# A change to a kernel

A Trainium2 kernel in raw Bass. Each change is traced through the code before it is run; then its result is given, and at the end why.

## The inputs

From the reference program:

~~~python
D_MODEL = 1024
BATCH = 1
SEQ = 512
DEPTH = 2
MLA_HEADS = 8
MLA_NOPE = 64
MLA_ROPE = 32
MLA_V = 64
MLA_Q_RANK = 256
MLA_KV_RANK = 128
ROPE_BASE = 10000.0
Q_BLOCK = 128
POS_MAX_OFFSET = 4096
MLSTM_HEADS = 4
MLSTM_DH = 64
MLSTM_CHUNK = 64
M_INIT = -1e30
SSD_HEADS = 4
SSD_HEADDIM = 64
SSD_GROUPS = 2
SSD_HPG = SSD_HEADS // SSD_GROUPS
SSD_STATE = 128
SSD_CONV = 5
SSD_CHUNK = 128
MLA_OUT = MLA_HEADS * MLA_V
MLSTM_W = MLSTM_HEADS * MLSTM_DH
SSD_INNER = SSD_HEADS * SSD_HEADDIM
MIX_WIDTH = MLA_OUT + MLSTM_W + SSD_INNER
SSD_CONV_DIM = SSD_INNER + 2 * SSD_GROUPS * SSD_STATE
IN_SIZES = (MLA_Q_RANK, MLA_KV_RANK, MLA_ROPE,
            MLSTM_W, MLSTM_W, MLSTM_W, MLSTM_W, 4 * MLSTM_HEADS,
            SSD_INNER, SSD_CONV_DIM, 2 * SSD_HEADS)
IN_WIDTH = sum(IN_SIZES)
N_GROUPS = 4
EXPERTS_PER_GROUP = 4
N_EXPERTS = N_GROUPS * EXPERTS_PER_GROUP
TOP_K = 2
D_EXPERT = 256
DEEPNORM_ALPHA = (2 * DEPTH) ** 0.25
DEEPNORM_BETA = (8 * DEPTH) ** -0.25
def setup_inputs(seed=0):
    out = dict(first_inputs(seed))
    for name, value in second_inputs(seed + 1).items():
        if name != "x":
            out[name + "_2"] = value
    return out
def setup_inputs(seed=0):
    import zlib
    import numpy as np
    out = dict(_drawn_inputs(seed))
    spreads = {}
    factors = {'mla_q_norm': 8.0,
     'mla_kv_norm': 8.0,
     'mlstm_norm': 6.533,
     'ssd_conv_b': 3.964,
     'ssd_d': 8.0,
     'ssd_norm': 4.462,
     'router_group_b': 5.733,
     'router_expert_b': 7.81}
    for name, (base, spread) in spreads.items():
        noise = np.random.default_rng([zlib.crc32(name.encode()), seed]).standard_normal(out[name].shape)
        drawn = base * np.exp(spread * noise) if base else spread * noise
        out[name] = __import__('jax').numpy.asarray(drawn.astype(out[name].dtype))
    for name, factor in factors.items():
        out[name] = (out[name] * factor).astype(out[name].dtype)
    return out
~~~

## The kernel

This version passes the check below. Parts that the changes do not touch are left out, as marked.

~~~python
from contextlib import ExitStack, contextmanager
import numpy as np
import concourse.bass as bass
from concourse import mybir
F32 = mybir.dt.float32
F32R = mybir.dt.float32r
I32 = mybir.dt.int32
ALU = mybir.AluOpType
ACT = mybir.ActivationFunctionType
AX = mybir.AxisListType.X
P = 128
S = 512
T = S // P
D = 1024
KD = D // P
DEPTH = 2
BANK = 512
NBANK = 8
MASKED = -1e30
# ... lines 20 to 48 left out
HD = 64
HALF = HD // 2
B_MQ, B_MK, B_MV, B_DQ, B_DK, B_DV, B_SQ, B_SK, B_SV, B_IQ, B_IK, B_IW, IN2 = np.cumsum(
    [0, 256, 256, 256, 512, 512, 512, 256, 256, 256, 512, 64, 8]).tolist()
IDX_H = 8
N_TOP = min(256, S // 4)
D_FF = 2816
FF_CH = D_FF // F_CH
V2_Q, V2_K, V2_L, V2_S = 0, 192, 384, 640
# ... lines 58 to 60 left out
class Env:
    def __init__(self, nc):
        self.nc, self.ctx, self.sems = nc, None, {}
    def sem(self, stage, name):
        key = f"{stage}_{name}"
        if key not in self.sems:
            self.sems[key] = self.ctx.enter_context(self.nc.semaphore(key))
        return self.sems[key]
# ... lines 69 to 76 left out
class Link:
    def __init__(self, eng, sem):
        self.eng, self.sem, self.n = eng, sem, 0
    def __call__(self, ins):
        ins.then_inc(self.sem, 1)
        self.n += 1
        self.eng.wait_ge(self.sem, self.n)
def per_tile(ap, width):
    return ap.unsqueeze(2).to_broadcast([ap.shape[0], ap.shape[1], width])
class WeightStream:
    RAW, SPLIT, UNIT = 3, 2, 2048
    def __init__(self, env, sources):
        self.nc, self.env, self.sources, self.sent = env.nc, env, sources, 0
        self.loaded = [env.sem("stream", f"loaded{s}") for s in range(self.RAW)]
        self.hi_ready, self.lo_ready = env.sem("stream", "hi_ready"), env.sem("stream", "lo_ready")
        self.used = env.sem("stream", "used")
# ... lines 93 to 95 left out
    def load(self, sp, upto):
        for u in range(self.sent, min(upto, len(self.sources))):
            if u >= self.RAW:
                sp.wait_ge(self.lo_ready, u - self.RAW + 1)
            sp.dma_start(self.views(u, self.env.raw[:, u % self.RAW]), self.sources[u]
                         ).then_inc(self.loaded[u % self.RAW], 16)
            self.sent = u + 1
    def split_hi(self, act, u):
        act.wait_ge(self.loaded[u % self.RAW], 16 * (u // self.RAW + 1))
        if u >= self.SPLIT:
            act.wait_ge(self.used, u - self.SPLIT + 1)
# ... lines 107 to 116 stand in the diff
        pe.wait_ge(self.lo_ready, u + 1)
        return self.views(u, self.env.w_hi[:, u % self.SPLIT]), self.views(u, self.env.w_lo[:, u % self.SPLIT])
def product(nc, out, a, b, start, stop, **more):
    nc.tensor.matmul(out, a[0], b[0], start=start, stop=False, **more)
    nc.tensor.matmul(out, a[0], b[1], start=False, stop=False, **more)
    return nc.tensor.matmul(out, a[1], b[0], start=False, stop=stop, **more)
# ... lines 123 to 128 left out
def transpose_stage(env, stage, jobs):
    nc, ps, ident = env.nc, env.ps, env.ident
    pairs = isinstance(jobs[0][1], tuple)
    turned = env.sem(stage, "turned")
    act_copied, dve_copied = env.sem(stage, "act_copied"), env.sem(stage, "dve_copied")
    with nc.Block() as block:
# ... lines 135 to 146 left out
        def bank(eng, i):
            srcs, dst, scale = jobs[i]
# ... lines 149 to 151 left out
        def _(act):
            for i in range(0, len(jobs), 1 if pairs else 2):
                src, dst, scale = bank(act, i)
                nc.scalar.activation(dst[0] if pairs else dst, src, ACT.Copy if scale is None else ACT.Identity,
                                     scale=1.0 if scale is None else scale).then_inc(act_copied, 1)
        @block.vector
        def _(dve):
            for i in range(0 if pairs else 1, len(jobs), 1 if pairs else 2):
                src, dst, scale = bank(dve, i)
                if pairs:
                    dve.wait_ge(act_copied, i + 1)
                    hi = dst[0].bitcast(F32)
                    if scale is None:
                        ins = nc.vector.tensor_tensor(dst[1], src, hi, ALU.subtract)
                    else:
                        ins = nc.vector.scalar_tensor_tensor(out=dst[1], in0=src, scalar=scale, in1=hi,
                                                             op0=ALU.mult, op1=ALU.subtract)
                elif scale is None:
                    ins = nc.vector.tensor_copy(dst, src)
                else:
                    ins = nc.vector.tensor_scalar(dst, src, scale, None, ALU.mult)
                ins.then_inc(dve_copied, 1)
def weight_units(weights, width=BANK, rows=4 * P):
    K, N = weights.shape
    return [weights[r:min(r + rows, K), c:min(c + width, N)].rearrange("(k p) w -> p k w", p=P)
            for c in range(0, N, width) for r in range(0, K, rows)]
def project_stage(env, stage, first, jobs, alpha_x=None, prefetch=0):
    nc, ps, stream = env.nc, env.ps, env.stream
    act_done, dve_done = env.sem(stage, "act_stored"), env.sem(stage, "dve_stored")
    ends, units = [], []
    for c, (lhs, parts, w, pieces) in enumerate(jobs):
        for n, ks in enumerate(parts):
            units.append((c, ks, n == 0, n == len(parts) - 1))
        ends.append(len(units) - 1)
    N = len(units)
# ... lines 187 to 190 left out
        def _(sp):
            stream.load(sp, first + N + prefetch)
# ... lines 193 to 238 left out
def attention_stage(env, stage, units, scale, prob=None, prob_t=None, prefetch=0):
    nc, ps, ident, causal = env.nc, env.ps, env.ident, env.causal
    N = len(units)
    scores_ready, max_ready = env.sem(stage, "scores_ready"), env.sem(stage, "max_ready")
    exp_done, turned = env.sem(stage, "exp_done"), env.sem(stage, "turned")
    turned_copied, out_ready = env.sem(stage, "turned_copied"), env.sem(stage, "out_ready")
    out_stored, step = env.sem(stage, "out_stored"), env.sem(stage, "vector_step")
# ... lines 246 to 249 left out
        top = local.enter_context(nc.sbuf_tensor(f"{stage}_top", [P, N], F32))
# ... lines 251 to 256 left out
            def _(sp):
                env.stream.load(sp, prefetch)
# ... lines 259 to 265 left out
                        nc.tensor.matmul(score_bank(i, u["nk"]), u["q"], u["k"], start=True, stop=True
                                         ).then_inc(scores_ready, 1)
# ... lines 268 to 300 left out
                            link(nc.vector.tensor_tensor(sc, sc, u["mask"], ALU.add))
# ... lines 302 to 334 left out
    gains_loaded, var_ready, root_ready, shift_ready, centred, times_g, step = (env.sem(stage, n) for n in names)
# ... lines 336 to 343 left out
            def _(sp):
                sp.dma_start(gb[:, :], gains.to_broadcast([P, 2 * D])).then_inc(gains_loaded, 16)
# ... lines 346 to 376 left out
            def _(pool):
                pool.wait_ge(gains_loaded, 16)
                for t in range(2):
                    pool.wait_ge(times_g, t + 1)
                    nc.gpsimd.tensor_tensor(x[:, t, :], x[:, t, :], gb[:, D:2 * D], ALU.add)
def ffn_stage(env, stage, first, xt, chunks, x, prefetch=0):
    nc, ps, stream = env.nc, env.ps, env.stream
# ... lines 384 to 389 left out
    N = first_down + len(downs)
# ... lines 391 to 400 left out
            def _(sp):
                stream.load(sp, first + N + prefetch)
# ... lines 403 to 471 left out
def by_head(ap, heads):
    return ap.rearrange("p (h c) -> p h c", h=heads)
def x_transposes(env, src, dst, scale=None):
    return [([src[:, t, k * P:(k + 1) * P] for t in range(T)], dst[:, k, :],
             None if scale is None else scale[:, k:k + 1]) for k in range(KD)]
def pair_transposes(src, pair, scale=None):
# ... lines 478 to 487 left out
    step = env.sem("rope_table", "vector_step")
# ... lines 489 to 494 left out
        half = local.enter_context(nc.sbuf_tensor("rope_half", [P, T, ROPE // 2], F32))
        with nc.Block() as block:
            @block.sync
            def _(sp):
                sp.dma_start(pos_i[:, :], positions.rearrange("a (t p) -> p (a t)", p=P),
                             allow_slow_non_contiguous=True).then_inc(pos_loaded, 16)
# ... lines 501 to 518 left out
            def _(act):
                act.wait_ge(reduced, 1)
                nc.scalar.activation(sin, ang[:, :, :], ACT.Sin).then_inc(sines, 1)
                nc.scalar.activation(half[:, :, :], ang[:, :, :], ACT.Sin, scale=0.5).then_inc(sines, 1)
# ... lines 523 to 533 left out
    squares, roots, step = (env.sem("latent_norm", n) for n in ("squares_summed", "roots", "vector_step"))
    parts = ((CQ, Q_RANK, V_Q, 0), (CKV, KV_RANK, V_KV, Q_RANK))
    with ExitStack() as local:
        ss = local.enter_context(nc.sbuf_tensor("latent_ss", [P, 2, T], F32))
# ... lines 538 to 556 left out
            def _(act):
                act.wait_ge(squares, 1)
                for n, (c, w, g, o) in enumerate(parts):
                    nc.scalar.activation(ss[:, n, :], ss[:, n, :], ACT.Sqrt, scale=1.0 / w, bias=env.eps6
                                         ).then_inc(roots, 1)
def mla_rope_stage(env, proj, qn, kn, cos, sin):
    nc = env.nc
    step = env.sem("mla_rope", "vector_step")
# ... lines 565 to 580 left out
    ready, exp_done, ln_done = (env.sem("gates", n) for n in ("abs_ready", "exp_done", "ln_done"))
    a_exp, step, pool_step = (env.sem("gates", n) for n in ("a_exp", "vector_step", "pool_step"))
# ... lines 583 to 622 left out
            def _(act):
                nc.scalar.activation(na[:, :], vec[:, V_AL:V_AL + 8], ACT.Exp).then_inc(a_exp, 1)
                act.wait_ge(ready, 1)
                nc.scalar.activation(e[:, :, :], e[:, :, :], ACT.Exp, scale=-1.0).then_inc(exp_done, 1)
                act.wait_ge(exp_done, 1)
                nc.scalar.activation(ln[:, :, :], e[:, :, :], ACT.Ln, bias=1.0).then_inc(ln_done, 1)
            @block.gpsimd
            def _(pool):
                for t in range(T):
                    nc.gpsimd.tensor_copy(vx[:, t, :, 0:ML_D],
                                          proj[:, t, MV:MV + ML_H * ML_D].rearrange("p (h c) -> p h c", h=ML_H))
                nc.gpsimd.memset(vx[:, :, :, ML_D:ML_D + 1], 1.0)
def scan_stage(env, gates, cols):
    nc, ps, ident = env.nc, env.ps, env.ident
    turned, copied, scanned, back = (env.sem("scan", n) for n in ("turned", "copied", "scanned", "turned_back"))
    step = env.sem("scan", "vector_step")
    R = slice(None, None, -1)
    with ExitStack() as local:
        def tile(name, rows):
            return local.enter_context(nc.sbuf_tensor(f"scan_{name}", [rows, S], F32))
# ... lines 643 to 683 left out
    step, ready = env.sem("conv", "vector_step"), env.sem("conv", "conv_ready")
# ... lines 685 to 699 left out
        def _(act):
            for c in range(CC):
                act.wait_ge(step, (CONV - 1) * CC + c + 1)
                nc.scalar.activation(conv_out[:, c, :], conv_out[:, c, :], ACT.Silu)
def decay_stage(env, units, cols):
    nc, ps, ident = env.nc, env.ps, env.ident
    N = len(units)
    names = ("products_ready", "row_ready", "gap_ready", "exp_done", "weighted", "masked", "out_ready",
             "out_stored", "vector_step")
    products_ready, row_ready, gap_ready, exp_done, weighted, masked, out_ready, out_stored, step = (
        env.sem("decay", n) for n in names)
# ... lines 711 to 797 left out
    units = []
    for h in range(ML_H):
        base, chunk = (h % 2) * ML_D, h // 2
# ... lines 801 to 836 left out
        def _(act):
            env.nc.scalar.activation(cols[:, :, 16:24], cols[:, :, 16:24], ACT.Exp, scale=-1.0)
# ... lines 839 to 841 left out
    step, variances, roots, sig, silu = (env.sem("mixer_end", n) for n in names)
# ... lines 843 to 848 left out
        ss = local.enter_context(nc.sbuf_tensor("end_ss", [P, T * GE], F32))
# ... lines 850 to 898 left out
    nc, ps = env.nc, env.ps
    names = ("weights_loaded", "logits_ready", "shifted", "exp_done", "groups_chosen", "ranked", "vector_step")
    loaded, logits_ready, shifted, exp_done, chosen, ranked, step = (env.sem("router", n) for n in names)
    with ExitStack() as local:
        def tile(name, *shape):
            return local.enter_context(nc.sbuf_tensor(f"router_{name}", [P, *shape], F32))
        wr = tile("w", KD, NR)
        lg, e, acc = tile("logits", T, NR), tile("e", T, GROUPS), tile("acc", T, PER_GROUP)
        top, eq, rem = tile("top", T, 1), tile("eq", T, 4), tile("rem", T, 1)
        most, more = tile("most", 1), tile("more", 1)
        first, second, gp, tmp = tile("first", T, 4), tile("second", T, 4), tile("gp", T, 1), tile("tmp", T, 4)
        with nc.Block() as block:
            @block.sync
            def _(sp):
                sp.dma_start(wr[:, :, :], router_w.rearrange("(k p) c -> p k c", p=P),
                             allow_slow_non_contiguous=True).then_inc(loaded, 16)
# ... lines 915 to 988 left out
            def _(act):
                for n in range(2):
                    act.wait_ge(shifted, n + 1)
                    nc.scalar.activation(e[:, :, :], e[:, :, :], ACT.Exp).then_inc(exp_done, 1)
# ... lines 993 to 997 left out
        def _(act):
            for t in range(T):
                nc.scalar.activation(xp[0][:, t, :], x[:, t, :], ACT.Copy).then_inc(hi, 1)
            for t in range(T):
                act.wait_ge(lo, t + 1)
                nc.scalar.activation(x[:, t, :], x[:, t, :], ACT.Copy, scale=ALPHA)
        @block.vector
        def _(dve):
            for t in range(T):
                dve.wait_ge(hi, t + 1)
                nc.vector.tensor_tensor(xp[1][:, t, :], x[:, t, :], xp[0][:, t, :].bitcast(F32), ALU.subtract
                                        ).then_inc(lo, 1)
def places_stage(env, oh, rank, take, put):
    nc, ps, ident = env.nc, env.ps, env.ident
    placed, turned = env.sem("places", "placed"), env.sem("places", "turned")
    step = env.sem("places", "vector_step")
    jobs = [(g, st) for g in range(GROUPS) for st in range(2)]
    with nc.Block() as block:
        @block.sync
        def _(sp):
            env.stream.load(sp, env.stream.RAW)
# ... lines 1019 to 1037 left out
        def _(act):
            for i, (g, st) in enumerate(jobs):
                w = min(P, SLOTS - st * P)
                act.wait_ge(turned, i + 1)
                nc.scalar.activation(put[0:w, g, st, :], ps[0:w, i, :], ACT.Copy)
def expert_units(at):
    units, kinds = [], []
# ... lines 1045 to 1052 left out
    nc, ps, stream = env.nc, env.ps, env.stream
# ... lines 1054 to 1056 left out
     out_hi, out_lo, scattered, added, pad_zero) = (env.sem("experts", n) for n in names)
    FC = F_CH // P
    E, N = PER_GROUP, len(kinds)
# ... lines 1060 to 1071 left out
            def _(sp):
                stream.load(sp, N)
            @block.gpsimd
            def _(pool):
                for h in hidden:
                    nc.gpsimd.memset(h[:, :, SLOTS:2 * P].bitcast(F32), 0.0).then_inc(pad_zero, 1)
# ... lines 1078 to 1232 left out
def chunks_of(pair, n=KD):
    return [(pair[0][:, k, :], pair[1][:, k, :]) for k in range(n)]
def first_mixers(env, l, dram, x, vec, convw, cos, sin):
    nc = env.nc
    at = layer_of(dram, l)
    KP = [range(0, 4), range(4, 8)]
    NIN = -(-IN1 // BANK)
    units = weight_units(at("w_in")) + weight_units(at("mla_w_uq"), width=4 * QK) + weight_units(at("mla_w_ukv"))
    first_uq, first_out = 2 * NIN, 2 * NIN + 4
    env.stream = WeightStream(env, units + weight_units(at("w_out")))
    with ExitStack() as mix:
        def tile(ctx, name, *shape):
            return ctx.enter_context(nc.sbuf_tensor(name, [P, *shape], F32))
        y = tile(mix, "y1", T, D)
        proj = tile(mix, "proj1", T, IN1)
# ... lines 1248 to 1291 left out
            xs = tile(rec, "xs", T, SSD_H * SSD_P)
# ... lines 1293 to 1318 left out
def first_experts(env, l, dram, x, vec):
    nc = env.nc
    at = layer_of(dram, l)
    layernorm_stage(env, "ln1", at("ln1"), x)
    with ExitStack() as local:
        def tile(name, *shape):
            return local.enter_context(nc.sbuf_tensor(name, [P, *shape], F32))
# ... lines 1326 to 1334 left out
        take = local.enter_context(nc.sbuf_tensor("take", [P, GROUPS, T, SLOTS], F32R))
        put = local.enter_context(nc.sbuf_tensor("put", [P, GROUPS, 2, S], F32R))
        units, kinds = expert_units(at)
        env.stream = WeightStream(env, units)
# ... lines 1339 to 1344 left out
def layer_of(dram, l):
    def at(name):
# ... lines 1347 to 1353 left out
def load_small_stage(env, stage, pairs, prefetch):
    nc = env.nc
    loaded = env.sem(stage, "loaded")
    with nc.Block() as block:
        @block.sync
        def _(sp):
            for dst, src in pairs:
                sp.dma_start(dst, src).then_inc(loaded, 16)
            env.stream.load(sp, prefetch)
            sp.wait_ge(loaded, 16 * len(pairs))
# ... lines 1364 to 1367 left out
        def _(pool):
            nc.gpsimd.memset(xc[:, :, 0:PAD], 0.0)
            nc.gpsimd.memset(xc[:, :, PAD + S:], 0.0)
def rms_stage(env, stage, x, out):
    nc = env.nc
    squares, roots, step = (env.sem(stage, n) for n in ("squares_summed", "roots", "vector_step"))
    with nc.sbuf_tensor(f"{stage}_ss", [P, T], F32) as ss:
        with nc.Block() as block:
            @block.scalar
            def _(act):
                for t in range(T):
                    nc.scalar.activation(out[:, t, :], x[:, t, :], ACT.Square, accum_out=ss[:, t:t + 1]
                                         ).then_inc(squares, 1)
                act.wait_ge(squares, T)
                nc.scalar.activation(ss[:, :], ss[:, :], ACT.Sqrt, scale=1.0 / D, bias=env.eps6).then_inc(roots, 1)
            @block.vector
            def _(dve):
                link = Link(dve, step)
                dve.wait_ge(roots, 1)
# ... lines 1387 to 1508 stand in the diff
    NH, W = 4, 128
    with ExitStack() as local:
        sq = local.enter_context(nc.sbuf_tensor("diff_sq", [P, NH * W], F32))
        ss = local.enter_context(nc.sbuf_tensor("diff_ss", [P, T * NH], F32))
        gain = local.enter_context(nc.sbuf_tensor("diff_gain", [P, W], F32))
        with nc.Block() as block:
            @block.vector
            def _(dve):
# ... lines 1517 to 1524 left out
                v.tensor_scalar(ss[:, :], ss[:, :], 1.0 / W, 1e-6, ALU.mult, ALU.add).then_inc(squares, 1)
                dve.wait_ge(roots, 1)
                link(v.reciprocal(ss[:, :], ss[:, :]))
                for t in range(T):
                    y = by_head(d1[:, t, :], NH)
                    link(v.tensor_tensor(y, y, per_tile(ss[:, t * NH:(t + 1) * NH], W), ALU.mult))
                    v.tensor_tensor(y, y, gain[:, :].unsqueeze(1).to_broadcast([P, NH, W]), ALU.mult)
            @block.scalar
            def _(act):
                act.wait_ge(squares, 1)
                nc.scalar.activation(ss[:, :], ss[:, :], ACT.Sqrt).then_inc(roots, 1)
def second_layer(env, l, dram, x):
# ... lines 1537 to 1546 stand in the diff
    env.stream = WeightStream(env, units + weight_units(w_down))
    with ExitStack() as local:
        def tile(ctx, name, *shape):
            return ctx.enter_context(nc.sbuf_tensor(name, [P, *shape], F32))
        vec2, gains = tile(local, "vec2", NV2), tile(local, "gains2", 2 * KD)
        env.lam_c = tile(local, "lam_c", 2)
        load_small_stage(env, "small2", [(vec2[:, :], at("vec2").to_broadcast([P, NV2])),
                                         (gains[:, :], at("gains2")),
                                         (env.lam_c[:, :], at("lam_init").to_broadcast([P, 2]))], env.stream.RAW)
        def normed_turned(ctx, stage, gain):
            ht = pair_tile(nc, ctx, f"{stage}_ht", KD, S)
            with nc.sbuf_tensor(f"{stage}_h", [P, T, D], F32) as h:
                rms_stage(env, f"{stage}_rms", x, h)
                transpose_stage(env, f"{stage}_t", pair_transposes(lambda t, k: h[:, t, k * P:(k + 1) * P], ht, gain))
# ... lines 1561 to 1588 stand in the diff
                units = []
                for name, nh, q0, k0 in (("moba", 4, 0, 2), ("diff", 8, 4, 8), ("dsa", 4, 12, 14)):
                    for h in range(nh):
                        for t in range(T):
                            nk = (t + 1) * P
                            u = dict(q=half(q0, h)[:, t * P:nk], k=half(k0, h)[:, 0:nk], nk=nk, mask="diag")
                            if name == "moba":
                                u["v"] = [proj[:, b, B_MV + h * HD:B_MV + (h + 1) * HD] for b in range(t + 1)]
                                u["dst"] = proj[:, t, B_MQ + h * HD:B_MQ + (h + 1) * HD]
                            elif name == "dsa":
# ... lines 1599 to 1605 stand in the diff
                                u["dst"] = second_of_pair[:, t, g] if h % 2 else proj[:, t, B_DQ:B_DQ + 512][:, g]
                            units.append(u)
                attention_stage(env, "attn2", units, HD ** -0.5, prefetch=first_out + 3)
            diff_end_stage(env, proj[:, :, B_DQ:B_DQ + 512], second_of_pair, vec2, lam[:, 0:1])
            yt = pair_tile(nc, mix, "y2t", KD, S)
            place = [B_MQ, B_MQ + P] + [B_DQ + c * P for c in range(4)] + [B_SQ, B_SQ + P]
            transpose_stage(env, "y2_t", pair_transposes(lambda t, k: proj[:, t, place[k]:place[k] + P], yt))
            jobs = [(chunks_of(yt), KP, BANK, [(lambda b: b, lambda t, n=n: x[:, t, n * BANK:(n + 1) * BANK])])
                    for n in range(2)]
            project_stage(env, "out2", first_out, jobs, alpha_x=1.0, prefetch=3)
        ht = normed_turned(local, "ffn", gains[:, KD:2 * KD])
        ffn_stage(env, "ffn", first_ffn, ht, FF_CH, x)
def build(nc, dram, out, debug=None):
    with ExitStack() as ctx:
        env = Env(nc)
        def tile(name, *shape):
            return ctx.enter_context(nc.sbuf_tensor(name, [P, *shape], F32))
        x = tile("x", T, D)
        env.raw = tile("weights_raw", WeightStream.RAW, WeightStream.UNIT)
        env.w_hi, env.w_lo = pair_tile(nc, ctx, "weights", WeightStream.SPLIT, WeightStream.UNIT)
        env.consts = tile("consts", NK)
        eps = tile("eps", 2)
        cos1, sin1 = tile("cos1", T, ROPE // 2), tile("sin1", T, ROPE // 2)
        env.ps = ctx.enter_context(nc.psum_tensor("ps", [P, NBANK, BANK], F32))
        env.ident = env.consts[:, K_ID:K_ID + P]
        env.keep_ge = env.consts[:, K_GE:K_GE + P]
        env.ones = env.consts[:, K_ONES:K_ONES + P]
        env.slot_numbers = env.consts[:, K_SLOT:K_SLOT + SLOTS]
        env.keep_le = env.consts[:, K_LE:K_LE + P]
        env.causal = env.consts[:, K_CAUSAL:K_CAUSAL + P]
        env.cos2 = env.consts[:, K_COS:K_COS + T * HALF].rearrange("p (t c) -> p t c", t=T)
        env.sin2 = env.consts[:, K_SIN:K_SIN + T * HALF].rearrange("p (t c) -> p t c", t=T)
        env.eps5, env.eps6 = eps[:, 0:1], eps[:, 1:2]
# ... lines 1639 to 1642 left out
            def _(sp):
                sp.dma_start(x[:, :, :], dram["x"].rearrange("a (t p) d -> p (a t) d", p=P)).then_inc(start_loaded, 16)
                sp.dma_start(env.consts[:, :], dram["consts"]).then_inc(start_loaded, 16)
                sp.wait_ge(start_loaded, 32)
            @block.vector
            def _(dve):
                nc.vector.memset(eps[:, 0:1], 1e-5)
                nc.vector.memset(eps[:, 1:2], 1e-6)
# ... lines 1651 to 1653 left out
        with env.semaphores(), nc.Fori(0, DEPTH) as l, ExitStack() as local:
            vec = local.enter_context(nc.sbuf_tensor("vec1", [P, NV1], F32))
            with nc.sbuf_tensor("convw", [P, CC, CONV + 1], F32) as convw:
# ... lines 1657 to 1665 left out
            def _(sp):
                sp.dma_start(out.rearrange("a (t p) d -> p (a t) d", p=P), x[:, :, :]).then_inc(saved, 16)
                sp.wait_ge(saved, 16)
# ... lines 1669 to 1719 left out
~~~

## The check

Each version is built for the chip and then run in the instruction-level simulator with its race detector on. The run must end, and the outputs must be finite and agree with the reference within bounds. A version can fail by a data race, a semaphore race, a deadlock, NaN or inf, wrong values, a read of memory that it has not written, or a refusal by the build. The simulator fills memory that was never written with NaN and refuses most reads of bytes that still belong to an earlier tile.

## Change 1, to the kernel above

~~~diff
--- before.py
+++ after.py
@@ -107,10 +107,10 @@
         n = int(np.prod(self.sources[u].shape[1:]))
         self.nc.scalar.activation(self.env.w_hi[:, u % self.SPLIT, 0:n], self.env.raw[:, u % self.RAW, 0:n], ACT.Copy
                                   ).then_inc(self.hi_ready, 1)
-    def split_lo(self, dve, u):
-        dve.wait_ge(self.hi_ready, u + 1)
+    def split_lo(self, eng, u):
+        eng.wait_ge(self.hi_ready, u + 1)
         n = int(np.prod(self.sources[u].shape[1:]))
-        self.nc.vector.tensor_tensor(self.env.w_lo[:, u % self.SPLIT, 0:n], self.env.raw[:, u % self.RAW, 0:n],
+        eng.tensor_tensor(self.env.w_lo[:, u % self.SPLIT, 0:n], self.env.raw[:, u % self.RAW, 0:n],
                                      self.env.w_hi[:, u % self.SPLIT, 0:n].bitcast(F32), ALU.subtract
                                      ).then_inc(self.lo_ready, 1)
     def ready(self, pe, u):
@@ -1387,122 +1387,229 @@
                 link(nc.vector.reciprocal(ss[:, :], ss[:, :]))
                 for t in range(T):
                     nc.vector.tensor_scalar(out[:, t, :], x[:, t, :], ss[:, t:t + 1], None, ALU.mult)
-def head_norm_stage(env, proj, vec2, scratch, ik2, iw, lam):
-    nc = env.nc
-    squares, roots, step = (env.sem("head_norm", n) for n in ("squares_summed", "roots", "vector_step"))
-    dots, exps = env.sem("head_norm", "lambda_dots"), env.sem("head_norm", "lambda_exps")
-    segs = [(B_MQ, 4, 0), (B_DQ, 8, 1), (B_SQ, 4, 2)]
+def index_score(proj, t):
+    return proj[:, t, B_IQ:B_IQ + (t + 1) * P]
+def second_projection_units(w_in):
+    units, jobs = [], []
+    for c, w, heads in ((B_IK, B_IW + IDX_H - B_IK, None), (B_IQ, BANK, None), (B_MQ, BANK, (0, (0, 1))),
+                        (B_DQ, BANK, (1, (0, 0))), (B_DK, BANK, (1, (1, 1))), (B_SQ, BANK, (2, (0, 1))),
+                        (B_MV, 256, None), (B_SV, 256, None), (B_DV, BANK, None)):
+        rows = P * min(KD, WeightStream.UNIT // w)
+        jobs.append((len(units), D // rows, c, w, heads))
+        units += weight_units(w_in[:, c:c + w], rows=rows)
+    return units, jobs
+def second_projection_stage(env, ht, jobs, proj, vec2, iw, lam):
+    nc, ps, ident, causal, stream = env.nc, env.ps, env.ident, env.causal, env.stream
+    names = ("tile_done", "tile_stored", "squared", "roots", "inverses", "scaled", "lambda_dots", "lambda_exps", "rotated",
+             "turned", "turned_copied", "logits_ready", "relu_done", "added", "vector_step")
+    (tile_done, tile_stored, squared, roots, inverses, scaled, dots, exps, rotated, turned, turned_copied, logits_ready,
+     relu_done, added, step) = (env.sem("proj2", n) for n in names)
+    TAKEN = -3e38
+    NH = BANK // HD
+    N = jobs[-1][0] + jobs[-1][1]
+    job_of = [c for c, j in enumerate(jobs) for _ in range(j[1])]
+    normed = [c for c, j in enumerate(jobs) if j[4]]
+    ends = {c: jobs[c][0] + jobs[c][1] - 1 for c in range(len(jobs))}
+    index_done = 2
+    tiles = list(range(N_TOP // P, T))
+    logits = [(t, h) for t in tiles for h in range(IDX_H)]
+    NTURN = IDX_H // 2 + 1
+    first = jobs[index_done][0] + 1
+    slots = [(u, t) for u in range(first, N) for t in range(T)]
+    turns_at = {slots[i // 2]: range(i, min(i + 2, NTURN)) for i in range(0, NTURN, 2)}
+    after = (NTURN + 1) // 2
+    logits_at = {slots[after + i // 3]: range(i, min(i + 3, len(logits))) for i in range(0, len(logits), 3)}
     with ExitStack() as local:
-        ss = local.enter_context(nc.sbuf_tensor("head_ss", [P, T, 32], F32))
-        lt = local.enter_context(nc.sbuf_tensor("lam_tmp", [P, 128], F32))
-        dot = local.enter_context(nc.sbuf_tensor("lam_dot", [P, 2], F32))
+        def tile(name, *shape):
+            return local.enter_context(nc.sbuf_tensor(name, [P, *shape], F32))
+        ss = tile("head_ss", len(normed), T, NH)
+        squares = tile("head_squares", HD)
+        ik2 = tile("ik2", T, P)
+        iqk_t = tile("iqk_t", NTURN, S)
+        relu = tile("index_relu", 2, S)
+        top = tile("index_top", T, 8)
+        a, b = tile("rope_a", T, NH + 1, HALF), tile("rope_b", T, NH + 1, HALF)
+        tables = tile("rope_tables", 2, 4, T, HALF)
+        lt, dot = tile("lam_tmp", HD), tile("lam_dot", 2)
+        iq = proj[:, :, B_IQ:B_IK + HD].rearrange("p t (h c) -> p t h c", h=IDX_H + 1)
         with nc.Block() as block:
+            @block.sync
+            def _(sp):
+                stream.load(sp, N + stream.RAW)
+            @block.tensor
+            def _(pe):
+                for n in range(N):
+                    c = job_of[n]
+                    u0, nu, col, w, _ = jobs[c]
+                    w_hi, w_lo = stream.ready(pe, n)
+                    ks = KD // nu
+                    for t in range(T):
+                        if n == u0 and c:
+                            pe.wait_ge(tile_stored, (c - 1) * T + t + 1)
+                        for j in range(ks):
+                            k = (n - u0) * ks + j
+                            lhs = tuple(x[:, k, t * P:(t + 1) * P] for x in ht)
+                            last = product(nc, ps[:, t, 0:w], lhs, (w_hi[:, j], w_lo[:, j]), k == 0, k == KD - 1)
+                        if n == ends[c]:
+                            last.then_inc(tile_done, 1)
+                        if t == T - 1:
+                            nc.tensor.nop().then_inc(stream.used, 1) if n == ends[c] else last.then_inc(stream.used, 1)
+                        for i in turns_at.get((n, t), ()):
+                            pe.wait_ge(rotated, 1)
+                            if i >= 4:
+                                pe.wait_ge(turned_copied, i - 3)
+                            for s in range(T):
+                                src = ik2[:, s, :] if i == NTURN - 1 else proj[:, s, B_IQ + i * P:B_IQ + (i + 1) * P]
+                                last = nc.tensor.transpose(ps[:, T + i % 4, s * P:(s + 1) * P], src, ident)
+                            last.then_inc(turned, 1)
+                        for i in logits_at.get((n, t), ()):
+                            s, h = logits[i]
+                            base = (h % 2) * HD
+                            pe.wait_ge(turned_copied, NTURN)
+                            if i >= 4:
+                                pe.wait_ge(relu_done, i - 3)
+                            nc.tensor.matmul(ps[:, T + i % 4, 0:(s + 1) * P],
+                                             iqk_t[base:base + HD, h // 2, s * P:(s + 1) * P],
+                                             iqk_t[base:base + HD, NTURN - 1, 0:(s + 1) * P], start=True, stop=True
+                                             ).then_inc(logits_ready, 1)
+            @block.scalar
+            def _(act):
+                act.wait_ge(dots, 1)
+                nc.scalar.activation(dot[:, :], dot[:, :], ACT.Exp).then_inc(exps, 1)
+                for n in range(-1, N):
+                    if n + 1 < N:
+                        stream.split_hi(act, n + 1)
+                    if n < 0:
+                        continue
+                    c = job_of[n]
+                    _, _, col, w, heads = jobs[c]
+                    for t in range(T):
+                        if n == ends[c]:
+                            act.wait_ge(tile_done, c * T + t + 1)
+                            nc.scalar.activation(proj[:, t, col:col + w], ps[:, t, 0:w], ACT.Copy
+                                                 ).then_inc(tile_stored, 1)
+                            if heads:
+                                act.wait_ge(tile_stored, c * T + t + 1)
+                            for h in range(NH if heads else 0):
+                                i = normed.index(c)
+                                nc.scalar.activation(squares[:, :], proj[:, t, col + h * HD:col + (h + 1) * HD],
+                                                     ACT.Square, accum_out=ss[:, i, t, h:h + 1]
+                                                     ).then_inc(squared, 1)
+                        for i in turns_at.get((n, t), ()):
+                            act.wait_ge(turned, i + 1)
+                            nc.scalar.activation(iqk_t[:, i, :], ps[:, T + i % 4, :], ACT.Copy
+                                                 ).then_inc(turned_copied, 1)
+                        for i in logits_at.get((n, t), ()):
+                            s, h = logits[i]
+                            act.wait_ge(logits_ready, i + 1)
+                            if i >= 2:
+                                act.wait_ge(added, i - 1)
+                            nc.scalar.activation(relu[:, i % 2, 0:(s + 1) * P], ps[:, T + i % 4, 0:(s + 1) * P],
+                                                 ACT.Relu, scale=HD ** -0.5).then_inc(relu_done, 1)
+                    if heads and n == ends[c]:
+                        i = normed.index(c)
+                        act.wait_ge(squared, (i + 1) * T * NH)
+                        nc.scalar.activation(ss[:, i, :, :], ss[:, i, :, :], ACT.Sqrt, scale=1.0 / HD, bias=env.eps6
+                                             ).then_inc(roots, 1)
+            @block.gpsimd
+            def _(pool):
+                for n in range(N):
+                    stream.split_lo(pool, n)
+                    for i, c in enumerate(normed):
+                        if n == ends[c] + 3:
+                            pool.wait_ge(inverses, i + 1)
+                            x = proj[:, :, jobs[c][2]:jobs[c][2] + BANK]
+                            for t in range(T):
+                                last = nc.gpsimd.tensor_tensor(by_head(x[:, t], NH), by_head(x[:, t], NH),
+                                                               per_tile(ss[:, i, t, :], HD), ALU.mult)
+                            last.then_inc(scaled, 1)
             @block.vector
             def _(dve):
                 link = Link(dve, step)
                 v = nc.vector
-                for t in range(T):
-                    o = 0
-                    for c, nh, _ in segs:
-                        w = 2 * nh * HD
-                        x = proj[:, t, c:c + w]
-                        link(v.tensor_tensor(scratch[:, t, 0:w], x, x, ALU.mult))
-                        last = v.reduce_sum(ss[:, t, o:o + 2 * nh], by_head(scratch[:, t, 0:w], 2 * nh), AX)
+                cos2, sin2 = env.cos2, env.sin2
+                def make_tables(g):
+                    for side, gains in enumerate((V2_Q, V2_K)):
+                        for half in range(2):
+                            o = gains + g * HD + half * HALF
+                            gain = vec2[:, o:o + HALF].unsqueeze(1).to_broadcast([P, T, HALF])
+                            v.tensor_tensor(tables[:, side, 2 * half], cos2, gain, ALU.mult)
+                            last = v.tensor_tensor(tables[:, side, 2 * half + 1], sin2, gain, ALU.mult)
+                    link(last)
+                def rotate(x1, x2, c1, s1, c2, s2, nh):
+                    shape = [P, T, nh, HALF]
+                    c1, s1, c2, s2 = (m.unsqueeze(2).to_broadcast(shape) for m in (c1, s1, c2, s2))
+                    p, q = a[:, :, 0:nh, :], b[:, :, 0:nh, :]
+                    v.tensor_tensor(p, x1, s1, ALU.mult)
+                    v.tensor_tensor(q, x2, s2, ALU.mult)
+                    v.tensor_tensor(x1, x1, c1, ALU.mult)
+                    link(v.tensor_tensor(x2, x2, c2, ALU.mult))
+                    v.tensor_tensor(x1, x1, q, ALU.subtract)
+                    return v.tensor_tensor(x2, x2, p, ALU.add)
+                def invert(i):
+                    dve.wait_ge(roots, i + 1)
+                    v.reciprocal(ss[:, i, :, :], ss[:, i, :, :]).then_inc(inverses, 1)
+                def rotate_job(i):
+                    _, _, col, w, (g, sides) = jobs[normed[i]]
+                    if i == 0 or jobs[normed[i - 1]][4][0] != g:
+                        make_tables(g)
+                    dve.wait_ge(scaled, i + 1)
+                    x = proj[:, :, col:col + BANK].rearrange("p t (h c) -> p t h c", h=NH)
+                    for part, side in enumerate(sides):
+                        xs = x[:, :, part * NH // 2:(part + 1) * NH // 2, :]
+                        last = rotate(xs[:, :, :, 0:HALF], xs[:, :, :, HALF:HD], *(tables[:, side, m] for m in range(4)),
+                                      NH // 2)
                         link(last)
-                        o += 2 * nh
-                v.tensor_scalar(ss[:, :, :], ss[:, :, :], 1.0 / HD, 1e-6, ALU.mult, ALU.add).then_inc(squares, 1)
+                def add_up(which):
+                    for i in which:
+                        t, h = logits[i]
+                        dve.wait_ge(relu_done, i + 1)
+                        sc, w = index_score(proj, t), iw[:, t, h:h + 1]
+                        r = relu[:, i % 2, 0:(t + 1) * P]
+                        if h == 0:
+                            ins = v.tensor_scalar(sc, r, w, None, ALU.mult)
+                        else:
+                            ins = v.scalar_tensor_tensor(out=sc, in0=r, scalar=w, in1=sc, op0=ALU.mult, op1=ALU.add)
+                        ins.then_inc(added, 1)
+                        dve.wait_ge(added, i + 1)
+                def find_top(rounds):
+                    for r in rounds:
+                        for t in tiles:
+                            last = v.max(top[:, t, :], index_score(proj, t))
+                        link(last)
+                        for t in tiles:
+                            last = v.match_replace(index_score(proj, t), top[:, t, :], index_score(proj, t), TAKEN)
+                        link(last)
                 for n in range(2):
-                    a = V2_L + 2 * n * HD
-                    link(v.tensor_tensor(lt[:, 0:HD], vec2[:, a:a + HD], vec2[:, a + HD:a + 2 * HD], ALU.mult))
-                    link(v.reduce_sum(dot[:, n:n + 1], lt[:, 0:HD], AX))
+                    o = V2_L + 2 * n * HD
+                    link(v.tensor_tensor(lt[:, :], vec2[:, o:o + HD], vec2[:, o + HD:o + 2 * HD], ALU.mult))
+                    link(v.reduce_sum(dot[:, n:n + 1], lt[:, :], AX))
                 v.tensor_scalar(dot[:, :], dot[:, :], 1.0, None, ALU.mult).then_inc(dots, 1)
-                dve.wait_ge(roots, 1)
-                link(v.reciprocal(ss[:, :, :], ss[:, :, :]))
-                for t in range(T):
-                    o = 0
-                    for c, nh, g in segs:
-                        x = by_head(proj[:, t, c:c + 2 * nh * HD], 2 * nh)
-                        link(v.tensor_tensor(x, x, per_tile(ss[:, t, o:o + 2 * nh], HD), ALU.mult))
-                        o += 2 * nh
-                        for side, gains in ((0, V2_Q), (1, V2_K)):
-                            xs = x[:, side * nh:(side + 1) * nh, :]
-                            gain = vec2[:, gains + g * HD:gains + (g + 1) * HD].unsqueeze(1).to_broadcast([P, nh, HD])
-                            link(v.tensor_tensor(xs, xs, gain, ALU.mult))
-                    for c, nh in ((B_MQ, 8), (B_DQ, 16), (B_SQ, 8), (B_IQ, 9)):
-                        x = by_head(proj[:, t, c:c + nh * HD], nh)
-                        a = scratch[:, t, 0:nh * HALF].rearrange("p (h c) -> p h c", h=nh)
-                        b = scratch[:, t, 512:512 + nh * HALF].rearrange("p (h c) -> p h c", h=nh)
-                        cos = env.cos2[:, t, :].unsqueeze(1)
-                        sin = env.sin2[:, t, :].unsqueeze(1)
-                        rope(nc, link, x[:, :, 0:HALF], x[:, :, HALF:HD], cos, sin, a, b, [P, nh, HALF])
-                for n in range(2):
-                    v.tensor_copy(ik2[:, :, n * HD:(n + 1) * HD], proj[:, :, B_IK:B_IK + HD])
-                v.tensor_scalar(iw, proj[:, :, B_IW:B_IW + IDX_H], IDX_H ** -0.5, None, ALU.mult)
                 dve.wait_ge(exps, 1)
                 link(v.tensor_tensor(lam, dot[:, 1:2], dot[:, 0:1], ALU.subtract))
-                v.tensor_tensor(lam, lam, env.lam_c[:, 0:1], ALU.subtract)
-            @block.scalar
-            def _(act):
-                act.wait_ge(squares, 1)
-                nc.scalar.activation(ss[:, :, :], ss[:, :, :], ACT.Sqrt).then_inc(roots, 1)
-                act.wait_ge(dots, 1)
-                nc.scalar.activation(dot[:, :], dot[:, :], ACT.Exp).then_inc(exps, 1)
-def index_stage(env, qk_t, ik_t, iw, score):
-    nc, ps, causal = env.nc, env.ps, env.causal
-    names = ("logits_ready", "relu_done", "added", "vector_step")
-    logits_ready, relu_done, added, step = (env.sem("index", n) for n in names)
-    TAKEN = -3e38
-    tiles = list(range(N_TOP // P, T))
-    units = [(t, h) for t in tiles for h in range(IDX_H)]
-    with ExitStack() as local:
-        relu = local.enter_context(nc.sbuf_tensor("index_relu", [P, 2, S], F32))
-        top = local.enter_context(nc.sbuf_tensor("index_top", [P, T, 8], F32))
-        with nc.Block() as block:
-            @block.tensor
-            def _(pe):
-                for i, (t, h) in enumerate(units):
-                    nk = (t + 1) * P
-                    base = (h % 2) * HD
-                    if i >= 4:
-                        pe.wait_ge(relu_done, i - 3)
-                    nc.tensor.matmul(ps[:, i % 4, 0:nk], qk_t[base:base + HD, 16 + h // 2, t * P:(t + 1) * P],
-                                     ik_t[base:base + HD, 0:nk], start=True, stop=True).then_inc(logits_ready, 1)
-            @block.scalar
-            def _(act):
-                for i, (t, h) in enumerate(units):
-                    nk = (t + 1) * P
-                    act.wait_ge(logits_ready, i + 1)
-                    if i >= 2:
-                        act.wait_ge(added, i - 1)
-                    nc.scalar.activation(relu[:, i % 2, 0:nk], ps[:, i % 4, 0:nk], ACT.Relu, scale=HD ** -0.5
-                                         ).then_inc(relu_done, 1)
-            @block.vector
-            def _(dve):
-                link = Link(dve, step)
-                v = nc.vector
-                for i, (t, h) in enumerate(units):
-                    nk = (t + 1) * P
-                    dve.wait_ge(relu_done, i + 1)
-                    sc, w = score(t), iw[:, t, h:h + 1]
-                    if h == 0:
-                        ins = v.tensor_scalar(sc, relu[:, i % 2, 0:nk], w, None, ALU.mult)
-                    else:
-                        ins = v.scalar_tensor_tensor(out=sc, in0=relu[:, i % 2, 0:nk], scalar=w, in1=sc,
-                                                     op0=ALU.mult, op1=ALU.add)
-                    ins.then_inc(added, 1)
-                    dve.wait_ge(added, i + 1)
+                link(v.tensor_tensor(lam, lam, env.lam_c[:, 0:1], ALU.subtract))
+                dve.wait_ge(tile_stored, index_done * T)
+                link(rotate(iq[:, :, :, 0:HALF], iq[:, :, :, HALF:HD], cos2, sin2, cos2, sin2, IDX_H + 1))
+                link(v.tensor_scalar(iw[:, :, :], proj[:, :, B_IW:B_IW + IDX_H], IDX_H ** -0.5, None, ALU.mult))
+                for n in range(2):
+                    last = v.tensor_copy(ik2[:, :, n * HD:(n + 1) * HD], proj[:, :, B_IK:B_IK + HD])
+                last.then_inc(rotated, 1)
+                add_up(range(0, IDX_H))
+                invert(0)
+                add_up(range(IDX_H, len(logits)))
                 for t in tiles:
-                    diag = score(t)[:, t * P:(t + 1) * P]
-                    link(v.tensor_tensor(diag, diag, causal, ALU.add))
-                for r in range(N_TOP // 8):
-                    for t in tiles:
-                        last = v.max(top[:, t, :], score(t))
-                    link(last)
-                    for t in tiles:
-                        last = v.match_replace(score(t), top[:, t, :], score(t), TAKEN)
-                    link(last)
+                    diag = index_score(proj, t)[:, t * P:(t + 1) * P]
+                    last = v.tensor_tensor(diag, diag, causal, ALU.add)
+                link(last)
+                ROUNDS = N_TOP // 8
+                share = ROUNDS // len(normed)
+                for i in range(len(normed)):
+                    rotate_job(i)
+                    if i + 1 < len(normed):
+                        invert(i + 1)
+                    find_top(range(i * share, (i + 1) * share if i + 1 < len(normed) else ROUNDS))
                 for t in tiles:
-                    last = v.tensor_scalar(score(t), score(t), TAKEN, MASKED, ALU.not_equal, ALU.mult)
+                    v.tensor_scalar(index_score(proj, t), index_score(proj, t), TAKEN, MASKED, ALU.not_equal, ALU.mult)
 def diff_end_stage(env, d1, d2, vec2, lam):
     nc = env.nc
     squares, roots, step = (env.sem("diff_end", n) for n in ("squares_summed", "roots", "vector_step"))
@@ -1537,10 +1644,11 @@
     nc = env.nc
     at = layer_of(dram, l)
     KP = [range(0, 4), range(4, 8)]
-    NIN = -(-IN2 // BANK)
     w_gate, w_up, w_down = at("w_gate_2"), at("w_up_2"), at("w_down_2")
-    units = weight_units(at("w_in_2")) + weight_units(at("w_out_2"))
-    first_out, first_ffn = 2 * NIN, 2 * NIN + 4
+    units, jobs = second_projection_units(at("w_in_2"))
+    first_out = len(units)
+    first_ffn = first_out + 4
+    units += weight_units(at("w_out_2"))
     for c in range(0, D_FF, F_CH):
         for w in (w_gate, w_up):
             units.append(w[:, c:c + F_CH].rearrange("(k p) w -> p k w", p=P))
@@ -1561,28 +1669,17 @@
             return ht
         with ExitStack() as mix:
             proj = tile(mix, "proj2", T, IN2)
+            iw, lam = tile(mix, "iw", T, IDX_H), tile(mix, "lam", 1)
             with ExitStack() as pre:
                 ht = normed_turned(pre, "attn", gains[:, 0:KD])
-                jobs = []
-                for c in range(0, IN2, BANK):
-                    w = min(BANK, IN2 - c)
-                    jobs.append((chunks_of(ht), KP, w,
-                                 [(lambda b, w=w: b[:, 0:w], lambda t, c=c, w=w: proj[:, t, c:c + w])]))
-                project_stage(env, "proj2", 0, jobs, prefetch=3)
-            ik2, iw, lam = tile(mix, "ik2", T, P), tile(mix, "iw", T, IDX_H), tile(mix, "lam", 1)
-            with nc.sbuf_tensor("head_scratch", [P, T, D], F32) as scratch:
-                head_norm_stage(env, proj, vec2, scratch, ik2, iw[:, :, :], lam[:, 0:1])
+                second_projection_stage(env, ht, jobs, proj, vec2, iw, lam[:, 0:1])
             with ExitStack() as heads:
-                qk_t = tile(heads, "qk_t", 21, S)
+                qk_t = tile(heads, "qk_t", 16, S)
                 cols = ([B_MQ + c * P for c in range(4)] + [B_DQ + c * P for c in range(8)]
-                        + [B_SQ + c * P for c in range(4)] + [B_IQ + c * P for c in range(4)])
-                jobs = [([proj[:, t, c:c + P] for t in range(T)], qk_t[:, n, :], None) for n, c in enumerate(cols)]
-                jobs.append(([ik2[:, t, :] for t in range(T)], qk_t[:, 20, :], None))
-                transpose_stage(env, "qk_t", jobs)
-                def score(t):
-                    return proj[:, t, B_DK:B_DK + (t + 1) * P]
-                index_stage(env, qk_t, qk_t[:, 20, :], iw, score)
-                second_of_pair = proj[:, :, B_IQ:B_IQ + 512]
+                        + [B_SQ + c * P for c in range(4)])
+                transpose_stage(env, "qk_t", [([proj[:, t, c:c + P] for t in range(T)], qk_t[:, n, :], None)
+                                              for n, c in enumerate(cols)])
+                second_of_pair = proj[:, :, B_DK:B_DK + 512]
                 def half(chunk, h):
                     base = (h % 2) * HD
                     return qk_t[base:base + HD, chunk + h // 2, :]
@@ -1599,7 +1696,7 @@
                                 u["v"] = [proj[:, b, B_SV + h * HD:B_SV + (h + 1) * HD] for b in range(t + 1)]
                                 u["dst"] = proj[:, t, B_SQ + h * HD:B_SQ + (h + 1) * HD]
                                 if t >= N_TOP // P:
-                                    u["mask"] = score(t)
+                                    u["mask"] = index_score(proj, t)
                             else:
                                 g = slice((h // 2) * P, (h // 2 + 1) * P)
                                 u["v"] = [proj[:, b, B_DV:B_DV + 512][:, g] for b in range(t + 1)]
~~~

### Trace

1. Hunks in order.
- `split_lo` takes any engine; it writes `w_lo` and increments `lo_ready`.
- `head_norm_stage` and `index_stage` go. `second_projection_units` and `second_projection_stage` arrive, using PSUM banks 0-3 for products and 4-7 for turns and logits, fifteen `proj2` semaphores, and about ten SBUF tiles.
- `second_layer` takes units and jobs from the new helper. `first_out` becomes `len(units)`.
- `iw` and `lam` move up, `qk_t` shrinks to 16 chunks, scores move to `B_IQ`, and `second_of_pair` moves to `B_DK`.

2. Offsets: MQ 0, MV 512, DQ 768, DK 1280, DV 1792, SQ 2304, SV 2816, IQ 3072, IK 3584, IW 3648, end 3656. The job units are IK (w=72, 8 k-chunks) 0; IQ 1-2; MQ 3-4; DQ 5-6; DK 7-8; SQ 9-10; MV 11; SV 12; DV 13-14. Thus N=15, `first_out`=15 and `first_ffn`=19. Every column up to 3656 is covered, and 8·72=576 fits in UNIT=2048. The attention prefetch is `first_out + 3`=18, equal to N+RAW.

3. Are the PSUM banks safe? Products use `ps[:, t, 0:w]`. A new job waits `tile_stored >= (c-1)*T+t+1` before its first write to bank t, and ACT reads after `tile_done >= c*T+t+1`. The four accumulations lie in four different banks. Turns 0-3 use banks 4-7, and turn 4 reuses bank 4 after `turned_copied >= 1`. Logits wait `turned_copied >= 5`; from i=4 they wait `relu_done >= i-3`, the reader of the same bank. Logits of the two row halves (base 0 and 64) fall in different banks, because i%4 keeps the parity of h. These pairs are ordered.

4. `nc.tensor.nop().then_inc(stream.used, 1)` is suspicious. The Trainium skill's PSUM page says a nop increment is not a completion signal. Can ACT overwrite a weight slot while its matmuls still read it? For u-2 = ends[c], `split_hi(u)` runs in ACT iteration u-1. ACT has by then executed, in iteration u-2, `act.wait_ge(tile_done, c * T + t + 1)` for t=3, whose increment sits on the last matmul. For example, split_hi(4) follows the tile_done=8 wait of unit 2. Pool's `w_lo` write waits `hi_ready >= u+1`, so it inherits that order.

5. Can a nop fire early and stand in for a non-final unit's matmul increment? split_hi(3) waits used>=2, meaning units 0 and 1, and the nop of unit 2 could contribute. It stands after unit 2's 48 matmuls on the same queue. TensorE matmuls complete in order, but nop completion relative to them is not guaranteed. To overtake, the nop must precede completion of a matmul 48 places earlier. This is a remote residual, open on the silicon model; in-order simulation would not meet it.

6. Deadlock check: turns and logits. Slots start at (4,0): turns {0,1}, {2,3}, {4}; logits three at a time from (4,3), through (6,2), 24 in all. PE at (4,0) waits `rotated`; DVE needs `tile_stored >= 8`, which comes from jobs 0-1 and is done by ACT iteration 2. DVE's earlier wait on `exps` is met by ACT's first instruction after `dots`. ACT at (4,3), logit 2, waits added>=1; DVE's `add_up` supplies that after relu 0. Logit 7 is issued at (5,1), needing lo_ready>=6, while Pool is free until n=7. `invert(0)` needs roots>=1, issued at the end of ACT iteration 4. This chain advances.

7. Deadlock check: Pool. It pauses at n=7, 9, 11 and 13 for inverses 1 to 4. At n=7 inverse 1 needs only logits 0-7 and iteration 4. At n=9 inverse 2 needs all logits (unit 6), scaled 1, and roots 2 (iteration 6). At n=11 inverse 3 needs scaled 2 and unit 8, whose low half Pool made at n=8. At n=13 inverse 4 needs scaled 3 and unit 10. Every prerequisite is earlier, and 13 < 15, so the fourth scaling happens. SP's load 17 waits lo_ready>=15, the last unit. No cycle exists.

8. Scores overwrite IQ: for t=3 they occupy 3072..3583, leaving IK and IW intact. Could a score land before a transpose reads IQ? The first `add_up` waits relu_done>=1, which follows a logit behind turned_copied>=5, hence all five turns. That closes it. Relu slots i%2 wait `added >= i-1`, the prior reader.

9. Normalisation order: ACT waits its own `tile_stored` before squaring; `squared` reaches (i+1)·32 before Sqrt; DVE inverts; Pool scales through `inverses`; DVE rotates after `scaled`. Each cross-engine link has a wait. Pool touches the same partitions per core, with the increment on the last of four instructions. ACT's repeated writes of the unused `squares` scratch are in FIFO on one engine, and nobody reads them.

10. `rotate`: p=x1·s1 and q=x2·s2, then x1·=c1, x2·=c2, a link, x1-=q and x2+=p. With tables (cos·g1, sin·g1, cos·g2, sin·g2) this equals gain followed by rotation. The link stands before the dependent reads. Both callers link the result. The g values 0,1,1,2 rebuild tables at jobs 0, 1 and 3, always after a link. `a[:, :, 0:nh]` holds up to nine heads, and APs have three free dimensions. `half*HALF` selects the right gain halves.

11. Top-k: share=4, giving rounds 0-3, 4-7, 8-11 and 12-15, 16 in total as before. Causal adds hit distinct tiles, then a link. The final `not_equal` reads after a link.

12. New operands: Pool's `tensor_tensor` uses SBUF only, so the ban on PSUM is kept. Its result goes to `w_lo`, a reduced-format pair tile. The Trainium skill does not say Pool may not write that dtype; no printed line refuses it.

13. Space in bytes: x 16384, raw 24576, weights 32768, proj 58496, ht 32768 give 164992; consts, vec2 and small tiles are about 8400; the new locals are 512+256+2048+10240+4096+128+9216+4096+264=30856. About 204250 against about 212,800. The width of `vec1` and whether it is still live are not shown, so the total cannot be closed, but roughly 8.6 KB remain.

14. Attention: scores stay in IQ as masks, and the odd diff outputs go into DK after `qk_t` took it. Chunks 12-15 are SQ and SK, matching `("dsa", 4, 12, 14)`. The mask and dst regions are disjoint.

15. No certain fault was found. The riskiest new access is the `w_hi`/`w_lo` reuse behind the nop, closed by ACT's `tile_done` wait. Residual doubt lies with the nop counting of step 5, Pool's output dtype and the unseen space share. The forecast is a pass.

Verdict before the run: it passes the check (chance of passing: 75 in 100).

### Result

The version failed with a semaphore race.

~~~text
SemaphoreRace: PE (I-8764) increments semaphore 224:stream_used from 2 to 3 and is not ordered after Activation (I-9599)'s wait for it >= 2, which can be met by PE (I-8714) (incremented it to 2) and also by this update: on hardware the wait may pass after either.
~~~

## Why change 1 failed

Another version passed the same check. Against the failing version:

~~~diff
--- before.py
+++ after.py
@@ -1423,7 +1423,7 @@
         def tile(name, *shape):
             return local.enter_context(nc.sbuf_tensor(name, [P, *shape], F32))
         ss = tile("head_ss", len(normed), T, NH)
-        squares = tile("head_squares", HD)
+        squares = tile("head_squares", NH, HD)
         ik2 = tile("ik2", T, P)
         iqk_t = tile("iqk_t", NTURN, S)
         relu = tile("index_relu", 2, S)
@@ -1450,10 +1450,10 @@
                             k = (n - u0) * ks + j
                             lhs = tuple(x[:, k, t * P:(t + 1) * P] for x in ht)
                             last = product(nc, ps[:, t, 0:w], lhs, (w_hi[:, j], w_lo[:, j]), k == 0, k == KD - 1)
-                        if n == ends[c]:
+                        if t == T - 1:
+                            last.then_inc(stream.used, 1)
+                        elif n == ends[c]:
                             last.then_inc(tile_done, 1)
-                        if t == T - 1:
-                            nc.tensor.nop().then_inc(stream.used, 1) if n == ends[c] else last.then_inc(stream.used, 1)
                         for i in turns_at.get((n, t), ()):
                             pe.wait_ge(rotated, 1)
                             if i >= 4:
@@ -1485,14 +1485,19 @@
                     _, _, col, w, heads = jobs[c]
                     for t in range(T):
                         if n == ends[c]:
-                            act.wait_ge(tile_done, c * T + t + 1)
+                            if t < T - 1:
+                                act.wait_ge(tile_done, c * (T - 1) + t + 1)
+                            else:
+                                act.wait_ge(stream.used, n + 1)
                             nc.scalar.activation(proj[:, t, col:col + w], ps[:, t, 0:w], ACT.Copy
                                                  ).then_inc(tile_stored, 1)
+                            i = normed.index(c) if heads else 0
                             if heads:
                                 act.wait_ge(tile_stored, c * T + t + 1)
+                            if heads and i * T + t:
+                                act.wait_ge(squared, (i * T + t) * NH)
                             for h in range(NH if heads else 0):
-                                i = normed.index(c)
-                                nc.scalar.activation(squares[:, :], proj[:, t, col + h * HD:col + (h + 1) * HD],
+                                nc.scalar.activation(squares[:, h, :], proj[:, t, col + h * HD:col + (h + 1) * HD],
                                                      ACT.Square, accum_out=ss[:, i, t, h:h + 1]
                                                      ).then_inc(squared, 1)
                         for i in turns_at.get((n, t), ()):
~~~

The rule comes from the message and the repair: a later increment that could also satisfy a wait must be ordered after that wait or, as in the repair, complete after the increment that the wait is meant for.

Job 0 is unit 0 and job 1 is units 1 and 2. So `stream.used` reaches 1 by unit 0's nop, 2 by unit 1's last matmul and 3 by unit 2's `nc.tensor.nop().then_inc(stream.used, 1)`. The wait is `split_hi(3)`: `act.wait_ge(self.used, u - self.SPLIT + 1)`, that is >= 2. I-8764, which takes the count from 2 to 3, is therefore unit 2's nop, and I-8714 is unit 1's last matmul: one wait and 4·4·3 = 48 matmuls fit between the ids.

A sequencer nop does not wait for earlier matmuls to complete. Unit 0's 1 plus an early nop already makes 2. ACT then overwrites `w_hi` slot 1 while unit 1 may still be reading it.

Hunk 2 puts every `used` increment on `last`, the t = 3 matmul, and leaves `tile_done` to t < 3. Hunk 3 makes ACT wait `stream.used` >= n + 1 for t = 3 and renumbers `tile_done`. This is a cure: the Trainium skill's TensorE page says matmuls complete in program order.

A chip could be harmed too: the PSUM page says a trailing nop is no completion signal, and the 64-deep TensorE queue has room for those 48 matmuls if each takes one place. Not run.

The trace in hindsight. Step 5 went wrong. It found exactly this pair, split_hi(3) waiting used>=2 against the nop of unit 2, and then called it "a remote residual" that "in-order simulation would not meet". Two things were assumed: that 48 matmuls are a safe distance, though the 64-deep queue may hold them all, and that the checker needs the overtaking to occur in simulated time, though a semaphore race is a matter of missing order. The message describes just what step 5 had found: a wait that an unordered later increment can also meet.

Step 4's `tile_done` protection holds only where u-2 ends a job. For u = 3 it is unit 1, which does not, and `split_hi(act, n + 1)` runs before iteration 2's `tile_done` waits. The last step nevertheless named that wait as closing the whole reuse.

Step 9 passed the overlapping writes of `squares` by FIFO alone. Hunks 1 and 3 give each head its own part, and hunk 3 waits on `squared` before reuse; whether the checker would have objected is not run.

To carry over. When a counting semaphore mixes matmul increments with increments on a trailing `nop`, take each wait value and check whether the nop's increment could supply it before the intended matmul completes. A number of instructions in between, within the TensorE queue's depth, is not an order.
